# A change to a kernel

A Trainium2 kernel in raw Bass. Each change is traced through the code before it is run; then its result is given, and at the end why.

## The inputs

From the reference program:

~~~python
D_MODEL = 1024
BATCH = 1
SEQ = 512
DEPTH = 2
DEC_BATCH = 1
DEC_SEQ = 64
PAST_LEN = 512
CHUNK = 64
Q_BLOCK = 128
HEAD_DIM = 64
N_HEADS = (3 * D_MODEL // 4) // HEAD_DIM
MIX_WIDTH = N_HEADS * HEAD_DIM
MEM_WIDTH = D_MODEL // 4
N_MEM_HEADS = MEM_WIDTH // HEAD_DIM
N_MEM = 256
D_FF = -(-8 * D_MODEL // (3 * 256)) * 256
N_FOX = (DEPTH + 1) // 2
N_SB = DEPTH // 2
FOX_IN = 3 * MIX_WIDTH + N_HEADS + MEM_WIDTH
SB_IN = 3 * MIX_WIDTH + MEM_WIDTH
EPS = 1e-6
SCALE = HEAD_DIM ** -0.5
kernel_name = "fox_stickbreak_memory_streaming_step"
_drawn_inputs = setup_inputs
def setup_inputs(seed: int = 0) -> dict:
    key = jax.random.key(seed)
    ks = jax.random.split(key, 24)
    nrm = lambda k, shape, s=1.0: jax.random.normal(k, shape, jnp.float32) * s
    return {
        "x_prompt": nrm(ks[0], (BATCH, SEQ, D_MODEL)),
        "x_sample": nrm(ks[1], (DEC_BATCH, DEC_SEQ, D_MODEL)),
        "mem_prompt": nrm(ks[2], (BATCH, N_MEM, D_MODEL)),
        "cache_fox_k": nrm(ks[3], (N_FOX, DEC_BATCH, PAST_LEN, N_HEADS, HEAD_DIM)),
        "cache_fox_v": nrm(ks[4], (N_FOX, DEC_BATCH, PAST_LEN, N_HEADS, HEAD_DIM)),
        "cache_fox_logf": jax.nn.log_sigmoid(2.0 + nrm(ks[5], (N_FOX, DEC_BATCH, PAST_LEN, N_HEADS))),
        "cache_sb_k": nrm(ks[6], (N_SB, DEC_BATCH, PAST_LEN, N_HEADS, HEAD_DIM)),
        "cache_sb_v": nrm(ks[7], (N_SB, DEC_BATCH, PAST_LEN, N_HEADS, HEAD_DIM)),
        "cache_mem_k": nrm(ks[8], (DEPTH, DEC_BATCH, N_MEM, N_MEM_HEADS, HEAD_DIM)),
        "cache_mem_v": nrm(ks[9], (DEPTH, DEC_BATCH, N_MEM, N_MEM_HEADS, HEAD_DIM)),
        "g_mix": 1.0 + nrm(ks[10], (DEPTH, D_MODEL), 0.02),
        "w_in_fox": nrm(ks[11], (N_FOX, D_MODEL, FOX_IN), D_MODEL ** -0.5),
        "b_f": 2.0 + nrm(ks[12], (N_FOX, N_HEADS), 0.5),
        "w_in_sb": nrm(ks[13], (N_SB, D_MODEL, SB_IN), D_MODEL ** -0.5),
        "g_mem": 1.0 + nrm(ks[14], (DEPTH, D_MODEL), 0.02),
        "w_mem_kv": nrm(ks[15], (DEPTH, D_MODEL, 2 * MEM_WIDTH), D_MODEL ** -0.5),
        "w_out": nrm(ks[16], (DEPTH, MIX_WIDTH + MEM_WIDTH, D_MODEL), (MIX_WIDTH + MEM_WIDTH) ** -0.5),
        "g_ffn": 1.0 + nrm(ks[17], (DEPTH, D_MODEL), 0.02),
        "w_gate_up": nrm(ks[18], (DEPTH, D_MODEL, 2 * D_FF), D_MODEL ** -0.5),
        "w_down": nrm(ks[19], (DEPTH, D_FF, D_MODEL), D_FF ** -0.5),
        "g_final": 1.0 + nrm(ks[20], (D_MODEL,), 0.02),
    }
def setup_inputs(seed=0):
    import zlib
    import numpy as np
    out = dict(_drawn_inputs(seed))
    spreads = {}
    factors = {'g_mem': 2.76, 'g_ffn': 2.871, 'g_final': 8.632, 'cache_sb_k': 8.0, 'cache_sb_v': 3.172}
    for name, (base, spread) in spreads.items():
        noise = np.random.default_rng([zlib.crc32(name.encode()), seed]).standard_normal(out[name].shape)
        drawn = base * np.exp(spread * noise) if base else spread * noise
        out[name] = __import__('jax').numpy.asarray(drawn.astype(out[name].dtype))
    for name, factor in factors.items():
        out[name] = (out[name] * factor).astype(out[name].dtype)
    return out
~~~

## The kernel

This version passes the check below. Parts that the changes do not touch are left out, as marked.

~~~python
from contextlib import ExitStack
import concourse.bass as bass
import concourse.mybir as mybir
import numpy as np
from concourse.alu_op_type import AluOpType as ALU
F32 = mybir.dt.float32
F32R = mybir.dt.float32r
BF16 = mybir.dt.bfloat16
ACT = mybir.ActivationFunctionType
AX = mybir.AxisListType.X
P = 128
D_MODEL = 1024
SEQ = 512
DEC = 64
PAST = 512
DEPTH = 2
HD = 64
HEADS = 12
N_MEM = 256
# ... lines 20 to 22 left out
SCALE = HD ** -0.5
BIG = 1e30
TOK = DEC + SEQ
HALF = TOK // 2
KT = D_MODEL // P
FT = D_FF // P
PAIRS = HEADS // 2
MEM_PAIRS = MEM_HEADS // 2
QT = SEQ // P
MB = N_MEM // P
KEYS_S = PAST + DEC
SLAB = KT * P
IN_TILES = 2 + 3 * PAIRS
OUT_TILES = KT
GU_TILES = 2 * FT
CHUNKS = (6, 8, 8)
CHUNK0 = (0, 6, 14)
OUT_PAIRS = KT // 2
PRODUCTS = 7
# ... lines 42 to 49 left out
ATTNS = MEM_PAIRS + PAIRS
UNITS = 2 * QT + 1
C_ID, C_MEAN, C_FOX, C_FOXS, C_SBN, C_SBNS, C_END = 0, 128, 256, 384, 448, 576, 640
# ... lines 53 to 55 left out
def at_least(eng, sem, value):
    if not (isinstance(value, int) and value <= 0):
        eng.wait_ge(sem, value)
def build(nc, x_t, mem_t, w_mkv, w_in, w_f, w_out, w_gu, w_dn, gains, b_f, ck, cv, clf, cmk, cmv,
          consts, y_t, k_o, v_o, lf_o, mk_o, mv_o):
    ctx = ExitStack()
    region = ExitStack()
    def sb(name, shape, dt=F32, stack=ctx):
        return stack.enter_context(nc.sbuf_tensor(name, shape, dt))
# ... lines 65 to 70 left out
    cst = sb("cst", [P, C_END])
    gain = sb("gain", [P, 7 * KT])
    mk = sb("mk", [P, DEPTH, MEM_PAIRS, N_MEM])
    mv = sb("mv", [P, DEPTH, MEM_PAIRS, MB * P])
    rstd = sb("rstd", [P, TOK])
    sumsq = sb("sumsq", [P, TOK])
    work_a = sb("work_a", [P, 2, TOK])
# ... lines 78 to 92 stand in the diff
    vs = at("vs", [P, 2, QT, P])
    vc, v = ([t[:, i] for i in range(2)] for t in (vcs, vs))
# ... lines 95 to 111 stand in the diff
    o_lo = sb("o_lo", [P, KT, TOK], F32R, inner)
    inner.close()
    m_raw = sb("m_raw", [P, KT, N_MEM], F32, region)
# ... lines 115 to 119 left out
    f_lo = sb("f_lo", [P, PRODUCTS, QT, HALF], F32R)
    f_new = sb("f_new", [P, 8, HALF])
    d_raw = sb("d_raw", [P, 4, QCOLS])
# ... lines 123 to 135 stand in the diff
    turned = psum("turned", [P, 512])
    out_ps = psum("out_ps", [P, 512])
    sem = lambda name: ctx.enter_context(nc.semaphore(name))
# ... lines 139 to 141 left out
    masks_made = sem("masks_made")
# ... lines 143 to 150 left out
    score_ready = sem("score_ready")
    score_free = sem("score_free")
    exp_in = sem("exp_in")
# ... lines 154 to 156 left out
    turned_ready = sem("turned_ready")
    turned_free = sem("turned_free")
    out_ready = sem("out_ready")
    out_hi = sem("out_hi")
    out_free = sem("out_free")
    qkv_ready = sem("qkv_ready")
    cache_in = [sem(f"cache_in{i}") for i in range(2)]
    cum_in = [sem(f"cum_in{i}") for i in range(2)]
# ... lines 165 to 180 left out
    zeroed = sem("zeroed")
    gate_in = sem("gate_in")
    gate_soft = sem("gate_soft")
    cum_made = sem("cum_made")
# ... lines 185 to 206 left out
    ident = cst[:, C_ID:C_ID + P]
    mean = cst[:, C_MEAN:C_MEAN + P]
    def raw(s, par, cols=SLAB):
# ... lines 210 to 221 left out
    MEM_ROUNDS = 2 * QT + 1
    PAIR_ROUNDS = 1 + 2 * QT + 2
    LAYER_ROUNDS = MEM_PAIRS * MEM_ROUNDS + PAIRS * PAIR_ROUNDS
    class Call:
        def __init__(self, layer, half, par, mem=False, tiles=(), spread=(0,) * UNITS, fill=0):
            self.layer, self.par, self.mem = layer, par, mem
            self.a = a = half * 2 + par
            self.last = isinstance(a, int) and a == ATTNS - 1
            self.stick = layer == 1 and not mem
            self.pair = None if mem else a - MEM_PAIRS
# ... lines 232 to 241 stand in the diff
            self.cums = half * 64
            self.tiles = tiles
            self.slabs = [fill * 6 + (layer_slab(layer) + t) for t, _ in tiles]
# ... lines 245 to 250 left out
        def sample_out(self):
            return score[:, 0, 0:P] if self.last else out_ps[:, 0:P]
        def buf(self, u):
            return (self.par + u) % 2
        def used(self, u):
            return self.use + (u + 1)
        def parts(self, u):
            w = self.width(u)
            if w > 512:
                return [(score[:, self.buf(u), 0:PAST], slice(0, PAST)), (out_ps[:, 0:DEC], slice(PAST, w))]
            return [(score[:, self.buf(u), 0:w], slice(0, w))]
# ... lines 262 to 274 stand in the diff
        last = Call(layer, ATTNS // 2 - 1, 1, False, [(IN_TILES, "o"), (IN_TILES + 1, "o")],
                    (0, 1, 2, 1, 1, 0, 0, 1, 1) + (1,) * 7)
        call(mem0, None, mem1)
        call(mem1, mem0, pair0)
        call(pair0, mem1, pair(1, 1, 8))
        with eng.Fori(0, (PAIRS - 2) // 2) as i:
            odd, even = pair(i + 1, 1, 8, i), pair(i + 2, 0, 11, i)
            call(odd, pair(i + 1, 0, 5, i), even)
            call(even, odd, pair(i + 2, 1, 14, i))
        call(last, pair(ATTNS // 2 - 1, 0, 5), None)
    def f_tile(j):
        chunk = max(c for c in range(len(CHUNKS)) if CHUNK0[c] <= j)
# ... lines 287 to 290 left out
    TAIL = ((5, 4), (3, 2), (6, 5), (4, 3), (7, 6))
# ... lines 292 to 304 left out
    def _(sp):
        def slab(s, par, src, cols=SLAB):
            if isinstance(s, int) and s in SPARE:
                sp.dma_start(raw(s, par), src).then_inc(spare_in[s - 2], 16)
                return
            at_least(sp, wlo_made, s - 7 if isinstance(s, int) and s < 10 else s - 1)
# ... lines 311 to 325 stand in the diff
                for hd in range(2):
                    row = cum_dram[bass.ds(c.pair * 2 + hd, 1), :]
                    sp.dma_start(ckb[par][:, hd, :], row[:, KEYS_S:].to_broadcast([P, SEQ])) \
# ... lines 329 to 334 stand in the diff
            tiles = slice(n * KT // 2, (n + 1) * KT // 2)
            sp.dma_start(m_raw[:, tiles, :], mem_t[:, tiles, :]).then_inc(mem_in[n], 16)
        slab(1, 1, w_mkv[0, 1])
        sp.dma_start(cst[:, :], consts).then_inc(const_in, 16)
        for s in range(2, 4):
            slab(s, s % 2, w_mkv[0, s])
        sp.dma_start(x[:, :, :], x_t).then_inc(x_in, 16)
        for s in range(4, MKV_SLABS):
            slab(s, s % 2, w_mkv[1, s % MKV_TILES])
        sp.dma_start(wf_raw[:, :], w_f).then_inc(wf_in, 16)
        sp.dma_start(bias_f[:, :], b_f).then_inc(wf_in, 16)
        sp.dma_start(lf[:, 0:PAST], clf).then_inc(clf_in, 16)
        for layer in range(DEPTH):
# ... lines 348 to 351 left out
            if layer:
                sp.wait_ge(d_done, LAYER_PRODUCTS * layer)
            else:
                sp.wait_ge(wlo_made, MKV_SLABS)
            cache(layer, 0, 0, True)
# ... lines 357 to 371 stand in the diff
                    slab(i * 2 + (s0 + IN_TILES + j), j,
                         w_out[layer, bass.ds(i * 2 + j, 1)].rearrange("a p c -> (a p) c"))
            def gate_up(t):
                slab(gu_slab(layer) + t, t % 2, w_gu[layer, 2 * f_tile(t // 2) + t % 2])
            def blocks(chunk, m):
# ... lines 377 to 379 left out
                if pair:
                    sp.wait_ge(dlo_made, (pair - 1) * PRODUCTS + 1)
                    sp.wait_ge(sums_made, (pair - 1) * 4 + 3)
# ... lines 383 to 423 left out
    def _(pool):
        def low(s, par, cols=SLAB):
            pool.wait_ge(whi_made, s + 1)
            pool.tensor_tensor(w_lo[par][:, 0:cols], raw(s, par, cols),
                               w_hi[par][:, 0:cols].bitcast(F32), ALU.subtract).then_inc(wlo_made, 1)
        def add_square(norm, m):
            if m:
                if m > 1:
                    pool.wait_ge(sq_added, norm * (KT - 1) + m - 1)
                pool.wait_ge(sq_made, norm * KT + m + 1)
                pool.tensor_tensor(sumsq[:, :], sumsq[:, :], work_c[:, m % 2, :], ALU.add) \
                    .then_inc(sq_added, 1)
# ... lines 436 to 442 stand in the diff
        for n in range(2):
            tiles = slice(n * KT // 2, (n + 1) * KT // 2)
# ... lines 445 to 456 left out
        for layer in range(DEPTH):
# ... lines 458 to 527 left out
    def _(pe):
# ... lines 529 to 540 left out
        def product(s, t, par, tpar, hi, lo, kts=KT, k0=0, first=True, last=True, before=None):
# ... lines 542 to 554 left out
        def turn_mem(s):
# ... lines 556 to 560 left out
            mm.then_inc(turned_ready, 1)
        for s in range(MKV_SLABS):
# ... lines 563 to 565 left out
            if s == 1:
                pe.wait_ge(const_in, 16)
                pe.wait_ge(m_sum_made, 1)
                for h in range(2):
                    pe.matmul(score[:, h, 0:P], mean, m_sum[:, h * P:(h + 1) * P],
# ... lines 571 to 600 stand in the diff
            for j in range(blocks):
                mm = pe.transpose(turned[:, j * P:(j + 1) * P], tile[:, j * P:(j + 1) * P], ident)
            if beside is not None:
                mm = pe.transpose(turned[:, blocks * P:(blocks + 1) * P], beside, ident)
            mm.then_inc(turned_ready, 1)
        def turn(c, u):
            pe.wait_ge(probs_ready, c.unit + (u + 1))
            turn_blocks(c.turned_round(u), work_b[:, c.buf(u), :], c.width(u) // P,
                        vf_z[:, 0:P] if u == 0 and not c.mem else None)
        def turn_rest(c):
# ... lines 611 to 632 stand in the diff
                               start=(j == 0), stop=(c.mem and j == count - 1))
            if not c.mem:
                mm = pe.matmul(c.sample_out(), vn[c.par][:, :], pts[:, QT * P:],
                               start=False, stop=True)
            mm.then_inc(out_ready, 1)
        def attention(c, prev, nxt):
            done = [0]
            def fill(pieces):
                for g in range(done[0], done[0] + pieces):
# ... lines 642 to 645 left out
                    if c.tiles[n][1] == "o":
                        row = (PAIRS, PAIRS + 1, 0, 1, 2, 3, 4)[k]
                        if row == 4:
                            pe.wait_ge(out_free, c.out)
                        passes(slot, row, o_hi[:, row, :], o_lo[:, row, :], slot, k == 0, False)
                    else:
                        mm = passes(slot, k, xg_hi[:, k, :], xg_lo[:, k, :], slot, k == 0, k == KT - 1)
                        if k == KT - 1:
                            mm.then_inc(slab_done, 1)
# ... lines 655 to 693 stand in the diff
                    if n == 0:
                        fill(2)
        for layer in range(DEPTH):
# ... lines 697 to 702 left out
            if layer == 0:
                pe.wait_ge(wf_lo_made, 1)
                pe.wait_ge(score_free, LAYER_USE[layer] + 2)
                for h in range(2):
                    for k in range(KT):
                        parts = ((wf_hi, xg_hi), (wf_hi, xg_lo), (wf_lo, xg_hi))
                        for n, (w, a) in enumerate(parts):
                            mm = pe.matmul(score[0:HEADS, h, 0:HALF], w[:, k * HEADS:(k + 1) * HEADS],
                                           a[:, k, h * HALF:(h + 1) * HALF],
# ... lines 712 to 726 stand in the diff
            with pe.Fori(1, OUT_TILES // 2) as i:
                for j in range(2):
# ... lines 729 to 735 left out
            def down(chunk, m):
                pair, kts = d_pair(layer, chunk, m), CHUNKS[chunk] // 2
                for r in range(PRODUCTS):
# ... lines 739 to 751 left out
                    for k in range(kts):
# ... lines 753 to 757 left out
                        for q, (w, a) in enumerate(((hi, f_hi), (hi, f_lo), (lo, f_hi))):
                            mm = pe.matmul(bank, w, a[:, f, k, :], start=(k == 0 and q == 0 and r in (0, 1, 3)),
                                           stop=(k == kts - 1 and q == 2), skip_group_check=True)
                    mm.then_inc(d_done, 1)
            for chunk, count in enumerate(CHUNKS):
                first, last = max(1, CHUNK0[chunk] // 2), (CHUNK0[chunk] + count) // 2
                with pe.Fori(first, last) as i:
                    for j in range(4):
# ... lines 766 to 772 stand in the diff
        pe.wait_ge(sq_made, KT * (2 * DEPTH + 1))
        pe.wait_ge(score_free, LAYER_USE[DEPTH])
        for h in range(2):
            cols = slice(h * HALF, (h + 1) * HALF)
            pe.matmul(score[:, h, 0:HALF], mean, sumsq[:, cols], start=True, stop=False)
            pe.matmul(score[:, h, 0:HALF], mean, work_c[:, (KT - 1) % 2, cols],
                      start=False, stop=True).then_inc(score_ready, 1)
    @block.scalar
    def _(act):
        def high(s, par, cols=SLAB):
# ... lines 783 to 788 left out
        def factor(use, width=TOK):
# ... lines 790 to 827 left out
        for s in range(MKV_SLABS):
# ... lines 829 to 839 left out
            if s == 6:
                act.wait_ge(wf_in, 32)
                act.activation(wf_hi[:, :], wf_raw[:, :], ACT.Copy).then_inc(wf_hi_made, 1)
            for m in X_BESIDE[s]:
# ... lines 844 to 850 stand in the diff
            act.wait_ge(score_ready, c.used(u))
            for z, cols in c.parts(u):
                act.activation(work_c[:, b, cols], z, ACT.Abs)
            act.drain()
            flat = work_c[:, b, 0:w]
            act.activation(flat, flat, ACT.Exp, scale=-1.0)
            act.drain()
            act.activation(flat, flat, ACT.Ln, bias=1.0).then_inc(soft_ready, 1)
        def exponential(c, u):
            b, w = c.buf(u), c.width(u)
            act.wait_ge(exp_in, c.unit + (u + 1))
# ... lines 862 to 880 stand in the diff
            if not c.mem:
                copy_round(c.turned_round(u) + 1, pts[:, QT * P:], turned[:, 0:P])
# ... lines 883 to 895 stand in the diff
                softplus(c, 0)
            for u in range(UNITS):
                if c.stick and u + 1 < UNITS:
                    softplus(c, u + 1)
                if u + 1 == UNITS and nxt is not None and nxt.stick:
                    softplus(nxt, 0)
# ... lines 902 to 916 stand in the diff
                        high(c.slabs[n] + 1, (c.tiles[n][0] + 1) % 2)
                if u == 1 and not c.mem:
# ... lines 919 to 921 left out
                        .then_inc(kv_stored, 16)
                    act.dma_start(v_o[c.layer, pair].rearrange("a p c -> (a p) c"), vf[:, :]) \
# ... lines 924 to 931 stand in the diff
            factor(LAYER_USE[layer])
            if layer == 0:
# ... lines 934 to 936 left out
                act.drain()
                act.activation(soft, soft, ACT.Exp, scale=-1.0)
                act.drain()
                act.activation(soft, soft, ACT.Ln, bias=1.0).then_inc(gate_soft, 1)
                act.wait_ge(cum_made, 1)
# ... lines 942 to 955 stand in the diff
                if m < OUT_TILES - 1:
                    high(s0 + IN_TILES + m + 2, m % 2)
# ... lines 958 to 1033 left out
    def _(dve):
# ... lines 1035 to 1076 left out
        def tile_out(slab, tpar, outs):
            dve.wait_ge(slab_done, slab + 1)
            for out, rows, scale in outs:
                src = acc[rows, tpar, :, 0:HALF]
                if scale is None:
                    last = dve.tensor_tensor(halves(out), src, halves(rstd[rows, :]), ALU.mult)
                else:
                    last = dve.scalar_tensor_tensor(out=halves(out), in0=src, scalar=scale,
                                                    in1=halves(rstd[rows, :]), op0=ALU.mult, op1=ALU.mult)
            return last
        def queries(slab, tpar, par, scale):
            dve.wait_ge(slab_done, slab + 1)
            for hd in range(2):
# ... lines 1090 to 1100 stand in the diff
                dve.wait_ge(soft_ready, c.pair * UNITS + (u + 1))
                tail = work_c[:, b, 0:w]
                for z, cols in c.parts(u):
                    dve.scalar_tensor_tensor(out=work_a[:, b, cols], in0=z, scalar=0.0, in1=work_c[:, b, cols],
                                             op0=ALU.max, op1=ALU.add)
                dve.drain()
                dve.tensor_tensor_scan(tail[:, ::-1], wide[:, ::-1], wide[:, ::-1], 0.0,
                                       ALU.add, ALU.bypass)
                dve.drain()
                for z, cols in c.parts(u):
                    last = dve.tensor_tensor(work_a[:, b, cols], z, work_c[:, b, cols], ALU.subtract)
                last.then_inc(exp_in, 1)
                dve.drain()
# ... lines 1114 to 1138 stand in the diff
            dve.reciprocal(inv[:, b:b + 1], total[:, b:b + 1])
            dve.drain()
            dve.tensor_scalar(work_b[:, b, 0:w], work_b[:, b, 0:w], inv[:, b:b + 1], None,
                              ALU.mult).then_inc(probs_ready, 1)
# ... lines 1143 to 1156 stand in the diff
            par = 0 if c.mem else 1 - c.par
            if what == "q":
                last = queries(slab, t % 2, par, -SCALE if c.layer == 0 else SCALE)
            elif what == "k":
                last = tile_out(slab, t % 2, [(kb[par][:, PAST:], slice(0, P), None)])
            else:
                if not c.mem:
                    dve.wait_ge(kv_stored, (c.a + (c.layer * PAIRS - 1)) * 32)
# ... lines 1165 to 1169 left out
            dve.sem_inc(acc_free, 1)
        def attention(c, prev, nxt):
            if prev is None:
                front(c, 0)
            for u in range(UNITS):
# ... lines 1175 to 1177 left out
                if u + 1 < UNITS:
                    front(c, u + 1)
                elif nxt is not None:
# ... lines 1181 to 1195 stand in the diff
            queries(s0, 0, 0, -SCALE).then_inc(qkv_ready, 1)
            dve.drain()
            dve.sem_inc(acc_free, 1)
            if layer == 0:
                y = work_a[0:HEADS, 0, :]
                dve.wait_ge(score_ready, LAYER_USE[layer] + 4)
                dve.tensor_tensor(halves(y), score[0:HEADS, :, 0:HALF], halves(rstd[0:HEADS, :]), ALU.mult)
                dve.drain()
                dve.sem_inc(score_free, 2)
                dve.wait_ge(wf_in, 32)
                dve.tensor_scalar(y, y, bias_f[:, 0:1], None, ALU.add).then_inc(gate_in, 1)
                dve.wait_ge(gate_soft, 1)
                dve.scalar_tensor_tensor(out=lf[:, PAST:], in0=y, scalar=0.0, in1=work_b[0:HEADS, 0, :],
                                         op0=ALU.min, op1=ALU.subtract)
# ... lines 1210 to 1225 stand in the diff
                dve.tensor_tensor(halves(x[:, m, :]), acc[:, m % 2, :, 0:HALF], halves(x[:, m, :]),
                                  ALU.add).then_inc(x_new, 1)
                dve.drain()
                dve.sem_inc(acc_free, 1)
# ... lines 1230 to 1331 left out
    rows, cols = w.shape
# ... lines 1333 to 1338 left out
    qs, ks = np.arange(P)[:, None] % DEC, np.arange(DEC)[None, :]
# ... lines 1340 to 1347 left out
def kernel(x_prompt, x_sample, mem_prompt, cache_fox_k, cache_fox_v, cache_fox_logf, cache_sb_k,
# ... lines 1349 to 1352 left out
    A = np.asarray
# ... lines 1354 to 1357 left out
    fox, stick = A(w_in_fox)[0], A(w_in_sb)[0]
# ... lines 1359 to 1387 left out
    outs = {
        "y_t": (P, KT, TOK),
        "k_o": (DEPTH, PAIRS, P, TOK),
        "v_o": (DEPTH, PAIRS, P, TOK),
        "lf_o": (HEADS, TOK),
        "mk_o": (DEPTH, MEM_PAIRS, P, N_MEM),
# ... lines 1394 to 1407 left out
    sample, prompt = slice(0, DEC), slice(DEC, TOK)
# ... lines 1409 to 1415 left out
~~~

## The check

Each version is built for the chip and then run in the instruction-level simulator with its race detector on. The run must end, and the outputs must be finite and agree with the reference within bounds. A version can fail by a data race, a semaphore race, a deadlock, NaN or inf, wrong values, a read of memory that it has not written, or a refusal by the build. The simulator fills memory that was never written with NaN and refuses most reads of bytes that still belong to an earlier tile. The race detector takes semaphore waits and drains, with what follows from them, as order. Queue order serves between TensorE's matmuls and transposes, except in the row-tile case below; on another engine it does not order a compute instruction's write after an earlier compute instruction's read, whatever the distance. It also counts as data races, when nothing orders them, two engines on one PSUM bank and 32-partition quadrant, reads included; two matmuls from different row tiles of one tiling mode into one bank and quadrant; and two Pool instructions in which different Q7 cores both read or both write the same 16 partitions, the cores being counted from each operand's start partition. A wait on an engine's compute instruction covers its earlier compute instructions. Most reads of SBUF or PSUM bytes last written under another tensor's name are refused, padding included.

## Change 1, to the kernel above

~~~diff
--- before.py
+++ after.py
@@ -78,15 +78,14 @@
     work_b = sb("work_b", [P, 2, TOK])
     work_c = sb("work_c", [P, 2, TOK])
     ident_b = sb("ident_b", [P, P], BF16)
-    mask_b = sb("mask_b", [P, P + DEC], BF16)
+    mask_b = sb("mask_b", [P, 2, P + DEC], BF16)
     eps = sb("eps", [P, 1])
     least = sb("least", [P, 2])
     total = sb("total", [P, 2])
     inv = sb("inv", [P, 2])
-    cq = sb("cq", [P, QT, HEADS])
-    cq_s = sb("cq_s", [P, PAIRS])
     at = lambda name, shape, dt=F32: sb(name, shape, dt, region)
-    qz = [at(f"qz{i}", [P, 2, TOK]) for i in range(2)]
+    qb = at("qb", [P, 2, TOK])
+    q = [qb[:, i, :] for i in range(2)]
     qs = [at(f"qs{i}", [P, 2 * DEC]) for i in range(2)]
     kb = [at(f"kb{i}", [P, PAST + TOK]) for i in range(2)]
     vcs = at("vcs", [P, 2, QT, P])
@@ -95,17 +94,17 @@
     vn = [at(f"vn{i}", [P, P]) for i in range(2)]
     vf_z = at("vf_z", [P, DEC + TOK])
     vf = vf_z[:, DEC:]
-    pt = at("pt", [P, QT, SEQ])
+    pt = [at(f"pt{i}", [P, QT, SEQ]) for i in range(2)]
     pts = at("pts", [P, QT * P + P])
     gates = at("gates", [P, 2, 2, SEQ])
     ckb = [gates[:, i] for i in range(2)]
-    ckbs = [at(f"ckbs{i}", [P, KEYS_S]) for i in range(2)]
-    cum = at("cum", [HEADS, PAST + TOK])
+    ckbs_cum = at("ckbs_cum", [P, 2 * KEYS_S])
+    ckbs = [ckbs_cum[:, i * KEYS_S:(i + 1) * KEYS_S] for i in range(2)]
+    cum = ckbs_cum[0:HEADS, 0:PAST + TOK]
     wf_raw = at("wf_raw", [P, KT * HEADS])
     wf_hi = at("wf_hi", [P, KT * HEADS], F32R)
     wf_lo = at("wf_lo", [P, KT * HEADS], F32R)
     bias_f = at("bias_f", [HEADS, 1])
-    dup = sb("dup", [HEADS, P], F32, region)
     lf = sb("lf", [HEADS, PAST + TOK], F32, region)
     inner = ExitStack()
     o_hi = sb("o_hi", [P, KT, TOK], F32R, inner)
@@ -123,13 +122,13 @@
     d_sum = sb("d_sum", [P, 2, QCOLS])
     d_hi = sb("d_hi", [P, RING, QCOLS], F32R)
     d_lo = sb("d_lo", [P, RING, QCOLS], F32R)
-    spare = [tile[:, 0:SLAB] for tile in (qz[0][:, :, :].rearrange("p h c -> p (h c)"),
-                                          qz[1][:, :, :].rearrange("p h c -> p (h c)"), kb[0], kb[1],
+    spare = [tile[:, 0:SLAB] for tile in (qb[:, :, :].rearrange("p i c -> p (i c)"),
+                                          pt[1][:, :, :].rearrange("p j c -> p (j c)"), kb[0], kb[1],
                                           vcs[:, :, :, :].rearrange("p i j c -> p (i j c)"),
                                           vs[:, :, :, :].rearrange("p i j c -> p (i j c)"))]
-    mvt = pt[:, :, 0:N_MEM]
+    mvt = pt[0][:, :, 0:N_MEM]
     m_sum = sumsq[:, 0:N_MEM]
-    m_sq = pt[:, :, :].rearrange("p j (a c) -> p (j a) c", a=2)
+    m_sq = pt[0][:, :, :].rearrange("p j (a c) -> p (j a) c", a=2)
     psum = lambda name, shape: ctx.enter_context(nc.psum_tensor(name, shape, F32))
     acc = psum("acc", [P, 2, 2, 512])
     score = psum("score", [P, 2, 512])
@@ -232,10 +231,10 @@
             self.o_tile = PAIRS + a if mem else a - MEM_PAIRS
             self.unit = (a + layer * ATTNS) * UNITS
             self.use = attn_use(layer, a)
-            start = 2 * DEPTH + 1 + layer * LAYER_ROUNDS
+            start = 2 * DEPTH + layer * LAYER_ROUNDS
             self.round = a * MEM_ROUNDS + start if mem else \
                 a * PAIR_ROUNDS + (start + MEM_PAIRS * (MEM_ROUNDS - PAIR_ROUNDS))
-            self.out = (a + layer * ATTNS) * 3
+            self.out = (a + layer * ATTNS) * 2
             self.qkv = layer * IN_TILES + a + 1 if mem else a * 3 + (layer * IN_TILES - 1)
             self.qk = self.qkv if mem else self.qkv - 1
             self.caches = (half + (layer * ATTNS // 2 + 1)) * 32
@@ -262,13 +261,13 @@
         def width(self, u):
             if u == 2 * QT:
                 return N_MEM if self.mem else KEYS_S
-            return N_MEM if self.mem else (u % QT + 1) * P
+            return N_MEM if self.mem else (u // 2 + 1) * P
         def turned_round(self, u):
             return self.round + (u if self.mem else u + 1)
     def calls(eng, layer, call):
         def pair(half, par, t, fill=0):
             return Call(layer, half, par, False, [(t + c, "qkv"[c]) for c in range(3)],
-                        (2, 2, 4, 3, 3, 2, 3, 3, 2), fill)
+                        (1, 3, 3, 3, 2, 3, 2, 3, 4), fill)
         mem0 = Call(layer, 0, 0, True, [(2, "k")], (1,) * 8 + (0,))
         mem1 = Call(layer, 0, 1, True, [(3, "q"), (4, "v")], (2,) * 7 + (1, 1))
         pair0 = pair(1, 0, 5)
@@ -311,15 +310,13 @@
             sp.dma_start(w_raw[:, par, 0:cols], src).then_inc(w_arrived[par], 16)
         def cache(layer, half, par, mem):
             c = Call(layer, half, par, mem)
-            at_least(sp, out_ready, 0 if layer == 0 and mem else c.out - 3)
+            at_least(sp, out_ready, 0 if layer == 0 and mem else c.out - (2 if mem else 3))
             if mem:
                 sp.dma_start(kb[par][:, 0:N_MEM], cmk[layer, par]).then_inc(cache_in[par], 16)
                 sp.dma_start(vc[par][:, 0:MB, :], cmv[layer, par].rearrange("p (j c) -> p j c", j=MB)) \
                     .then_inc(cache_in[par], 16)
                 return
             sp.dma_start(kb[par][:, 0:PAST], ck[layer, bass.ds(c.pair, 1)].rearrange("a p c -> (a p) c")) \
-                .then_inc(cache_in[par], 16)
-            sp.dma_start(vc[par][:, :, :], cv[layer, bass.ds(c.pair, 1)].rearrange("a p (j c) -> (a p) j c", j=QT)) \
                 .then_inc(cache_in[par], 16)
             if layer == 0:
                 sp.wait_ge(cum_out, 16)
@@ -329,6 +326,9 @@
                         .then_inc(cum_in[par], 16)
                     sp.dma_start(ckbs[par][hd * HD:(hd + 1) * HD, :],
                                  row[:, 0:KEYS_S].to_broadcast([HD, KEYS_S])).then_inc(cum_in[par], 16)
+            sp.wait_ge(out_ready, c.out - 2)
+            sp.dma_start(vc[par][:, :, :], cv[layer, bass.ds(c.pair, 1)].rearrange("a p (j c) -> (a p) j c", j=QT)) \
+                .then_inc(cache_in[par], 16)
         slab(0, 0, w_mkv[0, 0])
         sp.dma_start(gain[:, :], gains).then_inc(gain_in, 16)
         for n in range(2):
@@ -357,15 +357,15 @@
             cache(layer, 0, 1, True)
             for t in range(2, 8):
                 slab(s0 + t, t % 2, w_in[layer, t])
-                if t in (5, 6):
-                    cache(layer, 1, t - 5, False)
+                if t in (5, 7):
+                    cache(layer, 1, t // 7, False)
             with sp.Fori(0, (PAIRS - 2) // 2) as i:
                 for par in range(2):
                     for c in range(3):
                         t = 8 + 3 * par + c
                         slab(i * 6 + (s0 + t), t % 2,
                              w_in[layer, bass.ds(i * 6 + t, 1)].rearrange("a p c -> (a p) c"))
-                        if c == 1:
+                        if c == 2:
                             cache(layer, i + 2, par, False)
             with sp.Fori(0, OUT_TILES // 2) as i:
                 for j in range(2):
@@ -436,7 +436,7 @@
         def zero_rows(layer):
             tiles = [vf_z[:, 0:DEC]]
             for par in range(2):
-                tiles += [qz[par][HD:P, 0, :], qz[par][0:HD, 1, :], qs[par][HD:P, 0:DEC], qs[par][0:HD, DEC:]]
+                tiles += [qs[par][HD:P, 0:DEC], qs[par][0:HD, DEC:]]
             for n, tile in enumerate(tiles):
                 pool.memset(tile, 0.0).then_inc(zeroed, 1)
                 pool.wait_ge(zeroed, len(tiles) * layer + n + 1)
@@ -571,30 +571,37 @@
                               start=True, stop=True).then_inc(score_ready, 1)
             if s and (s - 1) % MKV_TILES >= 2:
                 turn_mem(s - 1)
-        def scores(c, u):
-            if u == 0:
+        def mask_on(c, u, out):
+            mask = mask_b[:, int(c.stick), P:] if u == 2 * QT else mask_b[:, int(c.stick), 0:P]
+            width = mask.shape[-1]
+            return pe.matmul(out[:, out.shape[-1] - width:], ident_b[:, :], mask, start=False, stop=True)
+        def scores(c, i):
+            if i == 0:
                 pe.wait_ge(qkv_ready, c.qk)
-            sample = u == 2 * QT
-            hd, i = divmod(u, QT)
-            if sample:
-                pe.wait_ge(cache_in[c.par], c.caches)
-                query = qs[c.par][:, :]
-                if not c.mem:
-                    pe.wait_ge(out_free, c.out + 1)
-                keys, own = kb[c.par], 0
-            else:
-                query = qz[c.par][:, hd, DEC + i * P:DEC + (i + 1) * P]
-                keys, own = (mk[:, c.layer, c.par, :], 0) if c.mem else (kb[c.par], KEYS_S)
-            pe.wait_ge(score_free, c.use + (u - 1))
-            parts = c.parts(u)
+            pe.wait_ge(score_free, c.use + 2 * i)
+            keys, own = (mk[:, c.layer, c.par, :], 0) if c.mem else (kb[c.par], KEYS_S)
+            cols = slice(DEC + i * P, DEC + (i + 1) * P)
+            outs = [score[:, c.buf(2 * i + hd), 0:c.width(2 * i)] for hd in range(2)]
+            for hd in range(2):
+                rows = slice(hd * HD, (hd + 1) * HD)
+                mm = pe.matmul(outs[hd], q[c.par][rows, cols], keys[rows, own:own + c.width(2 * i)],
+                               start=True, stop=c.mem)
+                if c.mem:
+                    mm.then_inc(score_ready, 1)
+            if not c.mem:
+                for hd in range(2):
+                    mask_on(c, 2 * i + hd, outs[hd]).then_inc(score_ready, 1)
+        def scores_sample(c):
+            pe.wait_ge(cache_in[c.par], c.caches)
+            if not c.mem:
+                pe.wait_ge(out_free, c.out)
+            pe.wait_ge(score_free, c.use + (2 * QT - 1))
+            parts = c.parts(2 * QT)
             for n, (out, cols) in enumerate(parts):
-                masked = c.stick and n == len(parts) - 1
-                mm = pe.matmul(out, query, keys[:, own + cols.start:own + cols.stop],
-                               start=True, stop=not masked)
-            if c.stick:
-                mask = mask_b[:, P:] if sample else mask_b[:, 0:P]
-                out, width = parts[-1][0], mask.shape[-1]
-                mm = pe.matmul(out[:, out.shape[-1] - width:], ident_b[:, :], mask, start=False, stop=True)
+                mm = pe.matmul(out, qs[c.par][:, :], kb[c.par][:, cols],
+                               start=True, stop=c.mem or n < len(parts) - 1)
+            if not c.mem:
+                mm = mask_on(c, 2 * QT, parts[-1][0])
             mm.then_inc(score_ready, 1)
         def turn_blocks(n, tile, blocks, beside=None):
             pe.wait_ge(turned_free, n)
@@ -611,22 +618,24 @@
             if not c.mem:
                 turn_blocks(c.turned_round(2 * QT) + 1,
                             work_b[:, c.buf(2 * QT), KEYS_S - P:KEYS_S], 1)
-        def values(c, hd):
-            pe.wait_ge(turned_free, c.turned_round(QT * (hd + 1) - 1) + 1)
-            if hd and not c.mem:
+        def values(c):
+            pe.wait_ge(turned_free, c.turned_round(2 * QT - 1) + 1)
+            if not c.mem:
                 pe.wait_ge(score_free, c.used(2 * QT))
-            at_least(pe, out_free, c.out + hd)
+            at_least(pe, out_free, c.out)
             count = MB if c.mem else QT
             for j in range(count):
                 c0 = 0 if c.mem else j * P
-                val = mv[:, c.layer, c.par, j * P:(j + 1) * P] if c.mem else v[c.par][:, j, :]
-                mm = pe.matmul(out_ps[:, c0:SEQ], val, pt[:, j, c0:SEQ], start=(j == 0),
-                               stop=(j == count - 1), skip_group_check=True)
+                for hd in range(2):
+                    rows, cols = slice(hd * HD, (hd + 1) * HD), slice(j * P + hd * HD, j * P + (hd + 1) * HD)
+                    val = mv[:, c.layer, c.par, cols] if c.mem else v[c.par][:, j, rows]
+                    mm = pe.matmul(out_ps[rows, c0:SEQ], val, pt[hd][:, j, c0:SEQ], start=(j == 0),
+                                   stop=(j == count - 1), skip_group_check=True)
             mm.then_inc(out_ready, 1)
         def values_sample(c):
             pe.wait_ge(turned_free, c.turned_round(2 * QT) + (1 if c.mem else 2))
             if not c.last:
-                pe.wait_ge(out_free, c.out + 2)
+                pe.wait_ge(out_free, c.out + 1)
             count = MB if c.mem else QT
             for j in range(count):
                 mm = pe.matmul(c.sample_out(), vc[c.par][:, j, :], pts[:, j * P:(j + 1) * P],
@@ -655,39 +664,38 @@
                 done[0] += pieces
             if prev is None:
                 scores(c, 0)
-                scores(c, 1)
             for u in range(UNITS):
                 pieces = c.spread[u]
                 half = pieces // 2
                 fill(pieces - half)
                 if u == 0 and prev is not None:
                     turn(prev, 2 * QT)
-                    values(prev, 1)
+                    values(prev)
                     turn_rest(prev)
                 if u == 1 and not c.mem:
                     pe.wait_ge(qkv_ready, c.qkv)
                     turn_blocks(c.round, vf[:, DEC:], QT)
-                if u == 1 and prev is not None:
+                if u == 3 and prev is not None:
                     values_sample(prev)
-                if u == QT + 1:
-                    values(c, 0)
                 fill(half)
                 if u:
                     turn(c, u - 1)
-                if u + 2 < UNITS:
-                    scores(c, u + 2)
-                elif nxt is not None:
-                    scores(nxt, u + 2 - UNITS)
+                if u in (0, 2, 4):
+                    scores(c, u // 2 + 1)
+                elif u == 6:
+                    scores_sample(c)
+                elif u == 7 and nxt is not None:
+                    scores(nxt, 0)
             if nxt is None:
                 fill(2)
                 turn(c, 2 * QT)
                 fill(1)
-                values(c, 1)
+                values(c)
                 turn_rest(c)
                 fill(1)
                 values_sample(c)
                 fill(1)
-                pe.wait_ge(out_free, c.out + 3)
+                pe.wait_ge(out_free, c.out + 2)
                 for n in range(2):
                     passes(n, PAIRS - 1, o_hi[:, PAIRS - 1, :], o_lo[:, PAIRS - 1, :], n, False, True) \
                         .then_inc(slab_done, 1)
@@ -712,15 +720,7 @@
                                            start=(k == 0 and n == 0), stop=(k == KT - 1 and n == 2))
                     mm.then_inc(score_ready, 1)
             product(s0 + 1, t0 + 1, 1, 1, xg_hi, xg_lo)
-            if layer == 0:
-                pe.wait_ge(cum_made, 1)
-                pe.wait_ge(turned_free, 2 * DEPTH)
-                for i in range(QT):
-                    pe.transpose(turned[:, i * HEADS:(i + 1) * HEADS],
-                                 cum[:, KEYS_S + i * P:KEYS_S + (i + 1) * P], ident[0:HEADS, 0:HEADS])
-                pe.transpose(turned[:, QT * HEADS:(QT + 1) * HEADS], dup[:, :],
-                             ident[0:HEADS, 0:HEADS]).then_inc(turned_ready, 1)
-            pe.wait_ge(zeroed, 9 * (layer + 1))
+            pe.wait_ge(zeroed, 5 * (layer + 1))
             pe.wait_ge(masks_made, 1)
             calls(pe, layer, attention)
             so, to = s0 + IN_TILES, t0 + IN_TILES
@@ -766,7 +766,7 @@
                         product(i * 4 + (sg + j), i * 4 + (tg + j), j % 2, j % 2, xg_hi, xg_lo)
                 if chunk == 0:
                     pe.wait_ge(score_free, attn_use(layer, ATTNS) + 2)
-                    pe.wait_ge(turned_free, 2 * DEPTH + 1 + (layer + 1) * LAYER_ROUNDS)
+                    pe.wait_ge(turned_free, 2 * DEPTH + (layer + 1) * LAYER_ROUNDS)
                 for m in range(OUT_PAIRS):
                     down(chunk, m)
         pe.wait_ge(sq_added, (KT - 1) * (2 * DEPTH + 1) - 1)
@@ -844,7 +844,8 @@
                 split_x(0, m, 0)
         act.wait_ge(const_in, 16)
         act.activation(ident_b[:, :], ident, ACT.Copy)
-        act.activation(mask_b[:, :], cst[:, C_SBN:C_END], ACT.Copy).then_inc(masks_made, 1)
+        act.activation(mask_b[:, :, :].rearrange("p a c -> p (a c)"), cst[:, C_FOX:C_END], ACT.Copy) \
+            .then_inc(masks_made, 1)
         copy_mem(MKV_SLABS - 1)
         def softplus(c, u):
             b, w = c.buf(u), c.width(u)
@@ -862,19 +863,23 @@
             if c.stick:
                 act.activation(work_b[:, b, 0:w], work_a[:, b, 0:w], ACT.Exp).then_inc(probs_ready, 1)
             else:
-                act.activation(work_b[:, b, 0:w], work_a[:, b, 0:w], ACT.Exp, bias=least[:, b:b + 1],
+                src = score[:, b, 0:w] if c.mem else work_a[:, b, 0:w]
+                act.activation(work_b[:, b, 0:w], src, ACT.Exp, bias=least[:, b:b + 1],
                                scale=-1.0, accum_out=total[:, b:b + 1]).then_inc(exp_out, 1)
+                if c.mem:
+                    act.drain()
+                    act.sem_inc(score_free, 1)
         def copy_round(n, out, src):
             act.wait_ge(turned_ready, n + 1)
             act.activation(out, src, ACT.Copy).then_inc(turned_free, 1)
         def copy_turned(c, u):
             n = c.width(u) // P
             if u < 2 * QT:
-                i = u % QT
+                i, hd = divmod(u, 2)
                 if u == 0 and not c.mem:
                     act.wait_ge(turned_ready, c.turned_round(u) + 1)
                     act.activation(vn[c.par][:, :], turned[:, P:2 * P], ACT.Copy)
-                copy_round(c.turned_round(u), pt[:, 0:n, i * P:(i + 1) * P],
+                copy_round(c.turned_round(u), pt[hd][:, 0:n, i * P:(i + 1) * P],
                            turned[:, 0:n * P].rearrange("p (j q) -> p j q", j=n))
                 return
             copy_round(c.turned_round(u), pts[:, 0:n * P], turned[:, 0:n * P])
@@ -883,13 +888,14 @@
         def out_high(c, n):
             act.wait_ge(out_ready, c.out + (n + 1))
             tile = bass.ds(c.o_tile, 1)
+            if n == 0:
+                act.activation(o_hi[:, tile, DEC:], out_ps[:, :].rearrange("p (a c) -> p a c", a=1),
+                               ACT.Copy).then_inc(out_hi, 1)
+                return
             for hd in range(2):
-                if n != 1 - hd:
-                    rows = slice(hd * HD, (hd + 1) * HD)
-                    cols = slice(0, DEC) if n == 2 else slice(DEC, TOK)
-                    src = c.sample_out()[rows, hd * DEC:(hd + 1) * DEC] if n == 2 else out_ps[rows, :]
-                    last = act.activation(o_hi[rows, tile, cols],
-                                          src.rearrange("p (a c) -> p a c", a=1), ACT.Copy)
+                rows = slice(hd * HD, (hd + 1) * HD)
+                src = c.sample_out()[rows, hd * DEC:(hd + 1) * DEC]
+                last = act.activation(o_hi[rows, tile, 0:DEC], src.rearrange("p (a c) -> p a c", a=1), ACT.Copy)
             last.then_inc(out_hi, 1)
         def attention(c, prev, nxt):
             if prev is None and c.stick:
@@ -902,15 +908,14 @@
                 exponential(c, u)
                 if u == 0 and prev is not None:
                     copy_turned(prev, 2 * QT)
-                    out_high(prev, 1)
+                if u == 1 and prev is not None:
+                    out_high(prev, 0)
                 if u == 1 and not c.mem:
                     copy_round(c.round, v[c.par][:, :, :], turned[:, :].rearrange("p (j c) -> p j c", j=QT))
                 if u:
                     copy_turned(c, u - 1)
-                if u == 1 and prev is not None:
-                    out_high(prev, 2)
-                if u == QT + 1:
-                    out_high(c, 0)
+                if u == 4 and prev is not None:
+                    out_high(prev, 1)
                 if u in c.starts:
                     n = c.starts.index(u)
                     if c.tiles[n][0] != IN_TILES + 1:
@@ -924,8 +929,8 @@
                         .then_inc(kv_stored, 16)
             if nxt is None:
                 copy_turned(c, 2 * QT)
+                out_high(c, 0)
                 out_high(c, 1)
-                out_high(c, 2)
         for layer in range(DEPTH):
             s0 = layer_slab(layer)
             high(s0 + 2, 0)
@@ -942,14 +947,6 @@
                 act.dma_start(cum_dram, cum[:, :]).then_inc(cum_out, 16)
                 act.dma_start(lf_o, lf[:, PAST:]).then_inc(lf_stored, 16)
             if layer == 0:
-                act.wait_ge(turned_ready, 2 * DEPTH + 1)
-                act.activation(cq[:, :, :], turned[:, 0:QT * HEADS].rearrange("p (i h) -> p i h", i=QT),
-                               ACT.Copy)
-                for hd in range(2):
-                    rows = slice(hd * HD, (hd + 1) * HD)
-                    last = act.activation(cq_s[rows, :],
-                                          turned[rows, QT * HEADS + hd:(QT + 1) * HEADS:2], ACT.Copy)
-                last.then_inc(turned_free, 1)
                 act.wait_ge(mem_stored, 16 * MKV_SLABS)
             calls(act, layer, attention)
             for m in range(OUT_TILES):
@@ -1090,11 +1087,10 @@
                 rows, cols = slice(hd * HD, (hd + 1) * HD), slice(hd * DEC, (hd + 1) * DEC)
                 dve.scalar_tensor_tensor(out=qs[par][rows, cols], in0=acc[rows, tpar, 0, 0:DEC], scalar=scale,
                                          in1=rstd[rows, 0:DEC], op0=ALU.mult, op1=ALU.mult)
-            return tile_out(slab, tpar, [(qz[par][0:HD, 0, :], slice(0, HD), scale),
-                                         (qz[par][HD:P, 1, :], slice(HD, P), scale)])
+            return tile_out(slab, tpar, [(q[par], slice(0, P), scale)])
         def front(c, u):
             b, w, sample = c.buf(u), c.width(u), u == 2 * QT
-            hd, i = divmod(u, QT)
+            i, hd = divmod(u, 2)
             wide = work_a[:, b, 0:w]
             if c.stick:
                 dve.wait_ge(probs_ready, c.unit + (u - 1))
@@ -1114,25 +1110,21 @@
                 dve.sem_inc(score_free, 1)
                 return
             dve.wait_ge(score_ready, c.used(u))
+            lowest = least[:, b:b + 1]
             if c.mem:
-                dve.tensor_copy(wide, score[:, b, 0:w])
-            else:
-                if u == 0:
-                    dve.wait_ge(cum_in[c.par], c.cums)
-                if sample:
-                    gate_q, gate_k = cq_s[:, bass.ds(c.pair, 1)], ckbs[c.par]
-                else:
-                    gate_q, gate_k = cq[:, i, bass.ds(c.pair * 2 + hd, 1)], ckb[c.par][:, hd, :]
-                for z, cols in c.parts(u):
-                    dve.scalar_tensor_tensor(out=work_a[:, b, cols], in0=z, scalar=gate_q,
-                                             in1=gate_k[:, cols], op0=ALU.subtract, op1=ALU.add)
-                dve.drain()
-                const, n = (C_FOXS, DEC) if sample else (C_FOX, P)
-                diag = work_a[:, b, w - n:w]
-                dve.tensor_tensor(diag, diag, cst[:, const:const + n], ALU.add)
+                dve.tensor_reduce(lowest, score[:, b, 0:w], AX, ALU.min).then_inc(exp_in, 1)
+                return
+            if u == 0:
+                dve.wait_ge(cum_in[c.par], c.cums)
+            gate_k = ckbs[c.par] if sample else ckb[c.par][:, hd, :]
+            for n, (z, cols) in enumerate(c.parts(u)):
+                if n:
+                    dve.drain()
+                last = dve.tensor_tensor_reduce(work_a[:, b, cols], z, gate_k[:, cols], 1.0, lowest if n else 3e38,
+                                                ALU.add, ALU.min, lowest)
+            last.then_inc(exp_in, 1)
             dve.drain()
             dve.sem_inc(score_free, 1)
-            dve.tensor_reduce(least[:, b:b + 1], wide, AX, ALU.min).then_inc(exp_in, 1)
         def normalize(c, u):
             b, w = c.buf(u), c.width(u)
             dve.wait_ge(exp_out, c.unit + (u + 1))
@@ -1143,14 +1135,15 @@
         def out_low(c, n):
             dve.wait_ge(out_hi, c.out + (n + 1))
             tile = bass.ds(c.o_tile, 1)
+            if n == 0:
+                dve.tensor_tensor(o_lo[:, tile, DEC:], out_ps[:, :].rearrange("p (a c) -> p a c", a=1),
+                                  o_hi[:, tile, DEC:].bitcast(F32), ALU.subtract).then_inc(out_free, 1)
+                return
             for hd in range(2):
-                if n != 1 - hd:
-                    rows = slice(hd * HD, (hd + 1) * HD)
-                    cols = slice(0, DEC) if n == 2 else slice(DEC, TOK)
-                    src = c.sample_out()[rows, hd * DEC:(hd + 1) * DEC] if n == 2 else out_ps[rows, :]
-                    last = dve.tensor_tensor(o_lo[rows, tile, cols],
-                                             src.rearrange("p (a c) -> p a c", a=1),
-                                             o_hi[rows, tile, cols].bitcast(F32), ALU.subtract)
+                rows = slice(hd * HD, (hd + 1) * HD)
+                src = c.sample_out()[rows, hd * DEC:(hd + 1) * DEC]
+                last = dve.tensor_tensor(o_lo[rows, tile, 0:DEC], src.rearrange("p (a c) -> p a c", a=1),
+                                         o_hi[rows, tile, 0:DEC].bitcast(F32), ALU.subtract)
             last.then_inc(out_free, 1)
         def fill_out(c, n):
             (t, what), slab = c.tiles[n], c.slabs[n]
@@ -1181,15 +1174,13 @@
                     front(nxt, 0)
                 if not c.stick and not early:
                     normalize(c, u)
-                if u < 2 and prev is not None:
-                    out_low(prev, u + 1)
-                if u == QT + 1:
-                    out_low(c, 0)
+                if u in (2, 5) and prev is not None:
+                    out_low(prev, u // 5)
                 if u in c.ends and c.tiles[0][1] != "o":
                     fill_out(c, c.ends.index(u))
             if nxt is None:
+                out_low(c, 0)
                 out_low(c, 1)
-                out_low(c, 2)
         for layer in range(DEPTH):
             s0 = layer_slab(layer)
             dve.wait_ge(rstd_made, 2 * layer + 2)
@@ -1210,16 +1201,12 @@
                 dve.drain()
                 dve.wait_ge(clf_in, 16)
                 for c0, c1 in ((0, KEYS_S), (KEYS_S, PAST + TOK)):
-                    dve.tensor_tensor_scan(cum[:, c0:c1], lf[:, c0:c1], lf[:, c0:c1], 0.0,
-                                           ALU.add, ALU.bypass)
-                dve.drain()
-                dve.tensor_copy(dup[:, 0:DEC], cum[:, PAST:KEYS_S])
-                dve.tensor_copy(dup[:, DEC:P], cum[:, PAST:KEYS_S]).then_inc(cum_made, 1)
+                    last = dve.tensor_tensor_scan(cum[:, c0:c1], lf[:, c0:c1], lf[:, c0:c1], 0.0,
+                                                  ALU.add, ALU.bypass)
+                last.then_inc(cum_made, 1)
             queries(s0 + 1, 1, 1, -SCALE).then_inc(qkv_ready, 1)
             dve.drain()
             dve.sem_inc(acc_free, 1)
-            if layer == 0:
-                dve.wait_ge(turned_free, 2 * DEPTH + 1)
             calls(dve, layer, attention)
             def residual(slab, m):
                 dve.wait_ge(slab_done, slab + 1)
~~~

### Trace

1. The diff, in order.
 - `mask_b` becomes [P, 2, 192] bf16; `cq`, `cq_s` and `dup` go.
 - `qz` becomes `qb` with views `q`; `pt` is doubled.
 - `ckbs` and `cum` share `ckbs_cum`.
 - `spare[0]` is `qb`, `spare[1]` is `pt[1]`; `mvt` and `m_sq` sit on `pt[0]`.
 - Constants: the turned start drops by 1, `out` counts 2 per call, and widths and units interleave heads (`u // 2`).
 - SP `cache`: new `out_ready` thresholds, the `vc` load goes last, and caches are issued one slab later.
 - Pool: 5 zeroed tiles per layer.
 - PE: `scores` writes two units with K=64 row tiles, masks come by matmul, `values` covers both heads, and there is a new schedule and new `score_free` waits.
 - ACT: memory units exponentiate straight from `score` and increment `score_free`; `out_high` moves.
 - DVE: `front` uses one `tensor_tensor_reduce`; `out_low` moves; the cum duplicates go.

2. Space and layout. In the region: `qz` to `qb` is -4608 B, `pt` +8192, `cum` -4352, `dup` -512, net -1280. Outside it: `mask_b` +384, `cq` and `cq_s` about -216. The total shrinks. The f and d tensors overlay the region. Gate/up results depend on the complete residual, hence on finished reads of `o_hi`, so a 1280-byte shift opens nothing in the printed lines.

3. Masks. `cst[:, C_FOX:C_END]` is columns 256..640, 384 values, equal to 2*192. Index 0 holds FOX (128) then FOXS (64), index 1 SBN and SBNS. `int(c.stick)` picks the right one. PE waits `masks_made`. The zeros of the identity times a finite 1e30 give 0. Dropping `cq` subtracts the same number from a whole softmax row, so the result is unchanged.

4. Do the K=64 matmuls meet in one bank? For i=0, head 0 goes to bank `buf(0)`, head 1 to `buf(1)`, which is the other one. The next pair is separated by `score_free`, which a reader raises. The mask matmul uses all 128 rows, which is another tiling mode. In `values`, both heads use K=128 and land on partitions 0:64 and 64:128, different quadrants, and `start` clears only written quadrants according to the Trainium skill's PSUM page. No conflict is found.

5. `ckbs_cum`: DVE scans into `cum`, `cum_made` lets ACT store it, and SP does `sp.wait_ge(cum_out, 16)` before the first load into `ckbs`. The PE transposes that also read `cum` are gone. The order is closed. `qb` as spare raw slab: queries follow `slab_done`, which follows the slab's splitting. `pt[1]` is first written by ACT after products of later slabs.

6. Caches. For a=4, `c.out`=8: the first wait is 5, which is `values(a=2)`. PE reached it after `score_free >= used(8)`, so `kb[0]`, `ckb[0]` and `ckbs[0]` are no longer read. The second wait is 6, which is `values_sample(a=2)`, so `vc[0]` is free. It is met at call 3, u=3, while slab 11 is wanted by ACT only around piece 16, u=6 (spread sums 1,4,7,10,12,15,17). SP does not block a needed slab. The last pair, a=7, waits 11 and 12 inside call 6, likewise.

7. Output order. `values(prev)` is at PE u=0, `out_high(prev, 0)` at ACT u=1 before `copy_turned(c, 0)` overwrites `pt[0]`, `out_low` at DVE u=2, `values_sample(prev)` at PE u=3 on `out_free >= prev.out + 1`, ACT u=4, DVE u=5. `scores_sample(c)` at PE u=6 waits `c.out`, already reachable. `turned` rounds keep the same order on PE and ACT: prev 8, rest, c.round, c 0. The removed cq round matches `2 * DEPTH`.

8. `score_free` for fox and stick calls. `scores(c, i)` waits `c.use + 2 * i`. At i=2 this is units 0 to 3, freed by `front(c, 3)` at DVE u=2, while PE stands at u=2. At i=3 it is units 0 to 5, freed at DVE u=4. The sample waits 7 units, `front(c, 6)` at DVE u=5. `scores(nxt, 0)` at PE u=7 waits all 9, `front(c, 8)` at DVE u=7. In a stick call that needs `softplus(c, 8)` at the top of ACT u=7, which follows only turns PE has made. These advance.

9. `score_free` for memory calls. DVE `front` now returns after `tensor_reduce(...).then_inc(exp_in, 1)` without freeing anything. The free is in ACT `exponential`: `if c.mem: act.drain(); act.sem_inc(score_free, 1)`. In the middle, PE u=2 `scores(c, 2)` needs `exponential(c, 3)` at ACT u=3. ACT gets there after `copy_turned(c, 1)`, and PE issued `turn(c, 1)` before the scores. That advances. In layer 0, mem1 to pair0: PE u=7 needs `exponential(mem1, 8)` at ACT u=8. ACT u=7 needs `turn(mem1, 6)`, issued at PE u=7 before the scores. That advances as well.

10. Does layer 1 make the same step? There pair0 has `stick` true, and the ACT loop of mem1 at u=8 reads, in order: `if u + 1 == UNITS and nxt is not None and nxt.stick: softplus(nxt, 0)`, and only then `exponential(c, u)`. `softplus(nxt, 0)` begins with `act.wait_ge(score_ready, c.used(u))`, that is pair0's use + 1. That count needs pair0's unit 0 scores. PE issues them in `scores(nxt, 0)` at mem1 u=7, after `pe.wait_ge(score_free, c.use + 2 * i)` with i=0: pair0's use, so all nine mem1 units must be free.

11. Who can supply the ninth? Units 0 to 7 of mem1 were freed by ACT at u=0..7. Unit 8 is freed only inside `exponential(mem1, 8)`, behind the blocked `softplus` in ACT's own queue. In the calls, DVE's increments are in the fox and stick branches of `front`. Pair0's `front(nxt, 0)` waits `soft_ready`, which the same softplus raises. The body of `attn_use` is left out, but `used(u)` numbers the units one by one, and the alternation of buffers from unit 8 to the next unit 0 agrees with nine uses per call. So ACT waits for PE, and PE waits for ACT. Before the change, DVE freed memory units in `front(c, 8)` at its u=7, and PE's wait was one lower (`c.use + (u - 1)`), so no cycle existed.

12. The remaining places. In `front` the second `tensor_tensor_reduce` reads `lowest` as its start value after a drain, with one PSUM tensor input. `least[:, b]` is rewritten two units later, after `normalize` waited `exp_out`. `zeroed` at 5 per layer equals 1 + 4 tiles. Nothing else is found.

13. Weighing. The cycle of steps 10 and 11 hangs on program order and counts alone, so it should occur on every schedule, in layer 1 at the passage from the second memory call to the first stick-breaking pair. No fault was found earlier in layer 0. The forecast is a deadlock.

Verdict before the run: it deadlocks (chance of passing: 4 in 100).

### Result

The version deadlocked.

~~~text
DeadlockException: Deadlock detected!
simulate(): machine quiescent with 32 timeline(s) still parked — deadlock:
  core 0 I-10500: parked on SemWait { wait: SyncWait { sync_type: semaphore, id: 119, ant_name: Some("score_ready"), wait_mode: sem_ge_imm, wait_value: Some(101), wait_reg: None }, receive_overhead_ns: 8 }
  core 0 I-1247: parked on SemWait { wait: SyncWait { sync_type: semaphore, id: 115, ant_name: Some("whi_made"), wait_mode: sem_ge_reg, wait_value: None, wait_reg: Some("Pool_tmp_1244") }, receive_overhead_ns: 35 }
  core 0 I-13515: parked on SemWait { wait: SyncWait { sync_type: semaphore, id: 122, ant_name: Some("exp_out"), wait_mode: sem_ge_imm, wait_value: Some(90), wait_reg: None }, receive_overhead_ns: 7 }
  core 0 I-500: parked on SemWait { wait: SyncWait { sync_type: semaphore, id: 127, ant_name: Some("out_ready"), wait_mode: sem_ge_imm, wait_value: Some(19), wait_reg: None }, receive_overhead_ns: 0 }
  core 0 I-5850: parked on SemWait { wait: SyncWait { sync_type: semaphore, id: 120, ant_name: Some("score_free"), wait_mode: sem_ge_imm, wait_value: Some(100), wait_reg: None }, receive_overhead_ns: 29 }
[cut]
~~~

## Trying a fix

Steps 10 and 11 found it: `score_ready` 101 is `softplus(nxt, 0)`, `score_free` 100 is `scores(nxt, 0)`, and `exp_out` 90 is `normalize(mem1, 8)`, all short of `exponential(mem1, 8)`. The repair must put that exponential before the softplus, keeping direct PSUM reads.

~~~diff
--- before.py
+++ after.py
@@ -904,7 +904,7 @@
                 if c.stick and u + 1 < UNITS:
                     softplus(c, u + 1)
+                exponential(c, u)
                 if u + 1 == UNITS and nxt is not None and nxt.stick:
                     softplus(nxt, 0)
-                exponential(c, u)
                 if u == 0 and prev is not None:
                     copy_turned(prev, 2 * QT)
~~~

`exponential(mem1, 8)` needs only `front(mem1, 8)`, which DVE does at u=7; its increment supplies the ninth free unit, so `scores(nxt, 0)` and then `softplus(nxt, 0)` advance. Between stick calls, `front(c, 8)` also precedes without `nxt`. No count or space total changes, and `work_c` keeps its order. The risk is a fault in layer 1, its stick calls or the overlays that the deadlock hid; passing is likely. Chance of passing: 77 in 100.

The patched version passed the check.

The run confirms the cure in the simulator; the patched version was not run on a chip. The patch removes the cycle at the passage from mem1 to pair0. It also puts the exponential first between stick calls, where no cycle existed, so `softplus(nxt, 0)` now stands behind it in ACT's queue there as well; a condition on `c.mem` would keep the old order there. The direct PSUM reads stay, as does the rest of the change.

## Why change 1 failed

The rule is the code's own: one engine's waits stand in program order, and here the counts close a cycle over two engines. A chip would hang likewise (not run); the hang page of the Trainium skill names an unsatisfiable set of semaphore waits as a usual cause.

The trace in hindsight. The forecast was right, by the real cause; steps 10 and 11 decided it. One detail of step 1 is false: not every cache is issued one slab later, since the layer's first pair still loads at `t == 5`; nothing later rests on it. The body of `attn_use` is left out, so step 11 inferred the count from `used(u)` and the alternation of buffers; the message's counts fit it. Step 2's remarks that the total shrinks and that the shift "opens nothing", and step 6's slab timing, leaned on partly left-out lines. The patched version, which keeps the layout, masks, shared `ckbs_cum`, cache waits and row-tiled scores, settles those doubts for the simulator only.

To carry over. When a change moves a semaphore's increment to another engine or raises the count waited for, walk the program order of the engine that increments and of the engines that wait, above all at a hand-over between calls where the next call is of another kind and its first wait is issued early.
